# A change to a kernel

A Trainium2 kernel in Tile. Each change is traced through the code before it is run; then its result is given, and at the end why.

## The inputs

From the reference program:

~~~python
D_MODEL = 1024
BATCH = 1
SEQ = 512
DEPTH = 1
CHUNK = 128
RET_HEADS = 4
RET_DK = 128
RET_DV = 256
RET_QK_W = RET_HEADS * RET_DK
RET_V_W = RET_HEADS * RET_DV
SGU_GROUPS = 4
SGU_W = 1024
SGU_GW = SGU_W // SGU_GROUPS
D_FF = 2816
CONV_W = 3
ROPE_BASE = 10000.0
EPS = 1e-6
IN_SPLITS = (RET_QK_W, RET_QK_W, RET_V_W, RET_V_W, SGU_W, SGU_W, D_MODEL, D_MODEL)
IN_W = sum(IN_SPLITS)
HEAD_DIM = 64
A_HEADS = 8
A_KV_HEADS = 2
IDX_HEADS = 8
IDX_DIM = 64
TOPK_MAX = 256
B_HEADS = 8
B_KV_HEADS = 2
WINDOW = 128
Q_BLOCK = 128
D_FF_2 = 4 * D_MODEL
ROPE_THETA = 10000.0
RMS_EPS = 1e-6
LN_EPS = 1e-6
A_Q = A_HEADS * HEAD_DIM
A_KV = A_KV_HEADS * HEAD_DIM
IDX_Q = IDX_HEADS * IDX_DIM
B_Q = B_HEADS * HEAD_DIM
B_KV = B_KV_HEADS * HEAD_DIM
SPLIT_SIZES = (A_Q, A_KV, A_KV, IDX_Q, IDX_DIM, IDX_HEADS, B_Q, B_KV, B_KV, D_MODEL, D_MODEL)
D_IN = sum(SPLIT_SIZES)
_drawn_inputs = setup_inputs
def setup_inputs(seed=0):
    out = dict(first_inputs(seed))
    for name, value in second_inputs(seed + 1).items():
        if name != "x":
            out[name + "_2"] = value
    return out
def setup_inputs(seed=0):
    import zlib
    import numpy as np
    out = dict(_drawn_inputs(seed))
    spreads = {}
    factors = {'sgu_ln_b': 3.733,
     'b_spatial': 4.121,
     'conv_b': 3.042,
     'attn_norm_w_2': 8.0,
     'idx_k_norm_w_2': 8.0,
     'idx_k_norm_b_2': 8.0,
     'sinks_2': 41.012,
     'mlp_norm_w_2': 4.093,
     'final_norm_w_2': 8.05}
    for name, (base, spread) in spreads.items():
        noise = np.random.default_rng([zlib.crc32(name.encode()), seed]).standard_normal(out[name].shape)
        drawn = base * np.exp(spread * noise) if base else spread * noise
        out[name] = __import__('jax').numpy.asarray(drawn.astype(out[name].dtype))
    for name, factor in factors.items():
        out[name] = (out[name] * factor).astype(out[name].dtype)
    return out
~~~

## The kernel

This version passes the check below. Parts that the changes do not touch are left out, as marked.

~~~python
from contextlib import ExitStack
import concourse.bass as bass
import concourse.tile as tile
from concourse import mybir
from concourse._compat import with_exitstack
F32 = mybir.dt.float32
F32R = mybir.dt.float32r
AF = mybir.ActivationFunctionType
ALU = mybir.AluOpType
AX = mybir.AxisListType
PSUM = bass.MemoryType.PSUM
P = 128
T = 512
NT = 4
D = 1024
KD = 8
EPS = 1e-6
FF1 = 2816
NEG = -3.0e38
CUT = -3.2e38
GONE = -3.4e38
# ... lines 22 to 29 stand in the diff
]
COL_OFF = {}
_o = 0
for _n, _w in COLS:
    COL_OFF[_n] = _o
    _o += _w
NCOLS = _o
ROWS = [
    ("g_pre_mix", 1024), ("g_post_mix", 1024), ("g_pre_ffn", 1024), ("g_post_ffn", 1024),
    ("attn_norm_w_2", 1024), ("mlp_norm_w_2", 1024), ("final_norm_w_2", 1024), ("b_spatial", 512),
    ("idx_k_norm_w_2", 64), ("idx_k_norm_b_2", 64), ("sinks_2", 8), ("ret_decay_logit", 8),
]
ROW_OFF = {}
_o = 0
for _n, _w in ROWS:
    ROW_OFF[_n] = (_o, _w)
    _o += _w
NROWS = _o
# ... lines 48 to 76 stand in the diff
    tc: tile.TileContext,
    x_in, cols_in, rows_in, wsp_in, tabs1_in, tabs2_in,
    w_in, w_ret_o, w_sgu_o, w_out, w_up, w_down,
    w_in_2, w_branch_a_2, w_branch_b_2, w_out_2, w_up_2, w_down_2,
    out,
):
    nc = tc.nc
    ctx.enter_context(tc.manual_schedule())
# ... lines 85 to 87 left out
    big = ctx.enter_context(tc.tile_pool(name="big", bufs=13))
    wraw = ctx.enter_context(tc.tile_pool(name="wraw", bufs=NB_RAW))
    wsplit = ctx.enter_context(tc.tile_pool(name="wsplit", bufs=NB_SPLIT))
# ... lines 91 to 93 left out
    wv = Weave()
    def bigt(shape, name, dt=F32):
        return big.tile(shape, dt, tag="big", name=name)
    def tmp(shape, name, dt=F32):
        return tp.tile(shape, dt, tag="t4", name=name)
    def tmp2(shape, name, dt=F32):
        return tp2.tile(shape, dt, tag="t2", name=name)
    def ps(name="ps"):
        return pp.tile([P, 512], F32, tag="ps", name=name)
    def sm(w, name):
        return small.tile([P, 16], F32, tag="sm", name=name)[:, :w]
    def split(hi, lo, src, eng=None):
        nc.scalar.activation(hi, src, AF.Copy)
        (eng or nc.vector).tensor_tensor(lo, src, hi.bitcast(F32), ALU.subtract)
    plan = []
    def a_units(src, c0, nf):
        return [(src, 0, KD, c0 + f * P, P) for f in range(nf)]
    def b_units(src, c0, ncol=512, K=KD):
        nk = 1024 // ncol if ncol > 100 else KD
        return [(src, k0, nk, c0, ncol) for k0 in range(0, K, nk)]
    def down_units(src, K):
# ... lines 115 to 123 stand in the diff
    plan += a_units(w_in, 5120, 8)
    plan += a_units(w_ret_o, 0, 8)
    plan += down_units(w_out, KD)
    for f in range(22):
        plan += a_units(w_up, f * P, 1) + a_units(w_up, FF1 + f * P, 1)
    plan += down_units(w_down, 22)
    plan += b_units(w_in_2, 768) + b_units(w_in_2, 1280, 72)
    plan += b_units(w_in_2, 1352) + b_units(w_in_2, 1864, 256)
    plan += b_units(w_in_2, 0) + b_units(w_in_2, 512, 256)
    plan += a_units(w_in_2, 3144, 8)
    plan += [(w_branch_b_2, 0, 4, c * 256, 256) for c in range(4)]
    plan += a_units(w_in_2, 2120, 8)
    plan += [(w_branch_a_2, 0, 4, c * 256, 256) for c in range(4)]
    plan += down_units(w_out_2, KD)
    plan += a_units(w_up_2, 0, 32)
    plan += down_units(w_down_2, 32)
# ... lines 140 to 146 stand in the diff
                src, k0, nk, c0, ncol = plan[self.n_dma]
                t = wraw.tile([P, nk, ncol], F32, tag="wr", name="wr")
                nc.sync.dma_start(
                    out=t,
# ... lines 151 to 178 stand in the diff
        nc.tensor.matmul(q, lhs[1], rhs[0], start=False, stop=stop)
    class Act:
        def __init__(self, name, K):
            n = (K + 3) // 4
            self.hi = [bigt([P, 4, T], name + "h", F32R) for _ in range(n)]
            self.lo = [bigt([P, 4, T], name + "l", F32R) for _ in range(n)]
        def at(self, k, a, b):
# ... lines 186 to 207 stand in the diff
                            for k in range(K):
                                mm(q_[:, 256:], wslice(u_, k, 0, P), act.at(k, 256, T),
                                   k == 0, k == K - 1)
# ... lines 211 to 248 stand in the diff
                            wv.finish(pend[t])
                    for k in range(un[2]):
                        mm(qs[t][:, :ncol], act.at(un[1] + k, t * P, (t + 1) * P),
# ... lines 252 to 260 stand in the diff
        n = K // 2
        tail = []
        for kp in range(n):
            a = act_pair(kp)
            for c in range(2):
                u = W.take(units[2 * kp + c])
                if kp >= n - 2:
                    tail.append((kp, c, a, u))
                    continue
                for t in range(NT):
                    for k in range(2):
# ... lines 272 to 277 stand in the diff
                for kp, c_, a, u in tail:
                    if c_ != c:
                        continue
# ... lines 281 to 290 stand in the diff
    def gload(name, eng=None):
        t = gpool.tile([P, D], F32, tag="g", name="g")
        (eng or nc.gpsimd).dma_start(out=t, in_=rows(name))
        nc.vector.tensor_scalar(t, t, 32.0, None, op0=ALU.mult)
        return t
# ... lines 296 to 306 stand in the diff
    nc.scalar.activation(junk[:, 0:1], nhalf, AF.Gelu_apprx_tanh)
    x0 = [bigt([P, 2, D], "x0") for _ in range(2)]
    def load_x(t):
        nc.sync.dma_start(out=x0[t // 2][:, t % 2, :], in_=x_in[t * P:(t + 1) * P, :])
    load_x(0)
    g_pre = gload("g_pre_mix", nc.scalar)
    cols = const.tile([P, NCOLS], F32, name="cols")
    nc.scalar.dma_start(out=cols, in_=cols_in)
    load_x(1)
    W.pump(1)
    load_x(2)
    load_x(3)
    W.pump()
    wsp = const.tile([P, 512], F32, tag="wsp", name="wsp")
    nc.sync.dma_start(out=wsp, in_=wsp_in)
    tabs1 = const.tile([P, NT, 192], F32, tag="tabs", name="tabs1")
    nc.sync.dma_start(out=tabs1, in_=tabs1_in.rearrange("(t p) c -> p t c", p=P))
    dec = const.tile([P, 8], F32, name="dec")
    nc.sync.dma_start(out=dec, in_=rows("ret_decay_logit"))
    idxn = const.tile([P, 2, 64], F32, name="idxn")
    nc.sync.dma_start(out=idxn[:, 0, :], in_=rows("idx_k_norm_w_2"))
    nc.sync.dma_start(out=idxn[:, 1, :], in_=rows("idx_k_norm_b_2"))
    sinkb = const.tile([P, 8], F32, name="sinkb")
    nc.sync.dma_start(out=sinkb, in_=rows("sinks_2"))
# ... lines 331 to 336 stand in the diff
        nc.gpsimd.tensor_tensor(r, r, nhalf, ALU.pow)
        return r
    def rms(xt):
# ... lines 340 to 347 stand in the diff
        for half in range(2):
            q = ps()
            for i in range(4):
                k = half * 4 + i
                nc.tensor.transpose(q[:, i * P:(i + 1) * P], xn[:, k * P:(k + 1) * P], ident)
            sl = slice(t * P, (t + 1) * P)
            split(dst.hi[half][:, :, sl], dst.lo[half][:, :, sl], q.rearrange("p (a b) -> p a b", a=4))
    def transposes(q, src, n):
        for i in range(n):
            nc.tensor.transpose(q[:, i * P:(i + 1) * P], src[:, i * P:(i + 1) * P], ident)
    def rope(q, dst, H, hf, cos, sin, grouped=False):
        n = H * 2 * hf
        v = q[:, :n].rearrange("p (h s c) -> p h s c", h=H, s=2)
        ta, tb = tmp2([P, n], "rope"), tmp2([P, n], "rope")
        a, b = (i.rearrange("p (h s c) -> p h s c", h=H, s=2) for i in (ta, tb))
        nc.vector.tensor_tensor(a, v, cos[:, None, None, :].to_broadcast([P, H, 2, hf]), ALU.mult)
        for s in range(2):
            nc.vector.tensor_tensor(
                b[:, :, s, :], v[:, :, 1 - s, :],
                sin[:, s, :][:, None, :].to_broadcast([P, H, hf]), ALU.mult)
        if grouped:
# ... lines 369 to 382 stand in the diff
        y = tmp([P, D], "y")
        for c in range(2):
            sl = slice(c * 512, (c + 1) * 512)
# ... lines 386 to 399 stand in the diff
        st = sm(12, "bn")
        for i in range(2):
            nc.vector.bn_stats(st[:, i * 6:(i + 1) * 6], zrow(t)[:, i * 512:(i + 1) * 512])
# ... lines 403 to 413 stand in the diff
        nc.tensor.matmul(q, ones, wsp, start=True, stop=True)
        nc.scalar.activation(rb[:, 0, :], q, AF.Copy)
        sguT = Act("sgu", 8)
        state["sgu"] = sguT
        ad = tmp([P, 8, P], "ad")
        for ci in range(8):
            g = ci // 2
# ... lines 421 to 427 stand in the diff
            for n in range(NT):
                nc.tensor.matmul(
                    q[:, n * P:(n + 1) * P], zrow(n)[:, ci * P:(ci + 1) * P], wsp[:, g * P:(g + 1) * P],
                    start=True, stop=True)
            y = tmp2([P, T], "sg")
            nc.vector.scalar_tensor_tensor(
                y.rearrange("p (a b) -> p a b", a=4), q.rearrange("p (a b) -> p a b", a=4),
                col("sgu_ln_g", ci), ad[:, ci, :][:, None, :].to_broadcast([P, 4, P]),
# ... lines 436 to 449 stand in the diff
    def log_gamma():
        na = sm(8, "d1")
        nc.vector.tensor_scalar(na, dec, -1.0, None, op0=ALU.mult)
        nc.vector.tensor_tensor(na, na, dec, ALU.min)
        e = sm(8, "d2")
        nc.scalar.activation(e, na, AF.Exp)
        s = sm(8, "d3")
        nc.vector.tensor_scalar(s, e, 2.0, None, op0=ALU.add)
        nc.vector.reciprocal(s, s)
        nc.vector.tensor_tensor(s, s, e, ALU.mult)
        s2 = sm(8, "d4")
        nc.vector.tensor_tensor(s2, s, s, ALU.mult)
        p = sm(8, "d5")
# ... lines 463 to 468 left out
    def decay(hd):
        dd = tmp([P, 896], "dd")
        nc.gpsimd.iota(dd, [[1, 896]], base=-384, channel_multiplier=-1,
                       allow_small_or_imprecise_dtypes=True)
        a = tmp([P, 896], "arg")
        nc.vector.tensor_scalar(a, dd, 0.0, lg[:, 4 + hd:5 + hd], op0=ALU.min, op1=ALU.mult)
        nc.vector.tensor_scalar(dd, dd, 0.0, lg[:, hd:hd + 1], op0=ALU.max, op1=ALU.mult)
        nc.vector.tensor_tensor(a, dd, a, ALU.subtract)
        nc.scalar.activation(a, a, AF.Exp)
        return a
    qT = bigt([P, 4, T], "qT")
    def ret_rope(q, t, dst):
        tb = tmp2([P, 4, 2, 64], "rq")
        rope(q, tb, 4, 64, tabs1[:, t, 0:64], tabs1[:, t, 64:192].rearrange("p (s c) -> p s c", s=2))
        yield 1
        q2 = ps()
        transposes(q2, tb.rearrange("p h s c -> p (h s c)"), 4)
        nc.scalar.activation(
# ... lines 487 to 500 stand in the diff
                lambda t, q, c=c: nc.scalar.activation(
                    v[t // 2][:, t % 2, c * 512:(c + 1) * 512], q, AF.Copy))
    wv.finish(ropes)
    gT = [bigt([P, 4, T], "gT") for _ in range(2)]
    def gt(f):
        return gT[f // 4][:, f % 4, :]
    log_gamma()
    dense_a(a_units(w_in, 2048, 8), hT, lambda f, q: nc.scalar.activation(gt(f), q, AF.Silu))
    def retention(hd):
        U = decay(hd)
        yield 1
        sT = [tmp2([P, T], "sT") for _ in range(4)]
        for mc in range(4):
            q = ps()
            nc.tensor.matmul(q, kT[:, hd, mc * P:(mc + 1) * P], qT[:, hd, :], start=True, stop=True)
            o = 384 - 128 * mc
# ... lines 517 to 523 stand in the diff
                n = n2 * 2 + j
                for mc in range(4):
# ... lines 526 to 541 stand in the diff
                nc.tensor.transpose(q[:, n * P:(n + 1) * P], ob[n // 2][:, n % 2, c * P:(c + 1) * P], ident)
            f = hd * 2 + c
            nc.vector.tensor_tensor(gt(f), q, gt(f), ALU.mult)
    rets = [wv.spawn(retention(hd), lag=1 + 3 * hd) for hd in range(4)]
    def ev(f, q):
        s = tmp2([P, T], "sig")
        nc.scalar.activation(s, q, AF.Sigmoid)
        nc.gpsimd.tensor_tensor(m(f), m(f), s, ALU.mult)
    dense_a(a_units(w_in, 6144, 8), hT, ev)
    aT = [bigt([P, 4, T], "aT")]
    dense_a(a_units(w_in, 5120, 4), hT,
            lambda f, q: nc.scalar.activation(aT[0][:, f, :], q, AF.Sigmoid))
    wv.finish(rets)
    aT.append(bigt([P, 4, T], "aT"))
    oT_ = Act("osT", 8)
    def os_split(f):
        split(oT_.hi[f // 4][:, f % 4, :], oT_.lo[f // 4][:, f % 4, :], gt(f))
# ... lines 559 to 562 left out
    dense_a(a_units(w_in, 5120 + 512, 4), hT, ev)
    mT = Act("mT", 8)
    def ev(f, q):
# ... lines 566 to 568 left out
        split(mT.hi[f // 4][:, f % 4, :], mT.lo[f // 4][:, f % 4, :], a)
    g_post = gload("g_post_mix")
    g_ffn = gload("g_pre_ffn")
    dense_a(a_units(w_ret_o, 0, 8), oT_, ev)
    xs = [bigt([P, 2, D], "xs") for _ in range(2)]
    def xrow(t):
        return xs[t // 2][:, t % 2, :]
    for t in range(NT):
        nc.gpsimd.dma_start(out=xrow(t), in_=x_in[t * P:(t + 1) * P, :])
# ... lines 578 to 589 stand in the diff
            hid[fa] = [tmp2([P, T], "hid") for _ in range(2)]
        o = hid[fa][side]
        f = fa + 22 * side
        nc.scalar.activation(o, q, AF.Identity, bias=col("conv_b", f), scale=col("conv_w1", f))
        nc.vector.scalar_tensor_tensor(
            o[:, 1:], q[:, :T - 1], col("conv_w0", f), o[:, 1:], ALU.mult, ALU.add)
        nc.vector.scalar_tensor_tensor(
            o[:, :T - 1], q[:, 1:], col("conv_w2", f), o[:, :T - 1], ALU.mult, ALU.add)
        if side == 1:
# ... lines 599 to 621 stand in the diff
    norms = []
# ... lines 623 to 632 stand in the diff
    causal = const.tile([P, P], F32, name="causal")
    nc.gpsimd.memset(causal, 0.0)
    nc.gpsimd.affine_select(causal, causal, [[-1, P]], ALU.is_ge, NEG, 0, 1)
    band = const.tile([P, 256], F32, name="band")
    nc.gpsimd.memset(band, 0.0)
    nc.gpsimd.affine_select(band, band, [[-1, 256]], ALU.is_ge, MASKED, 128, 1)
    nc.gpsimd.affine_select(band, band, [[1, 256]], ALU.is_gt, MASKED, 0, -1)
    iqT, bqT, aqT = None, None, None
    keys = bigt([P, 4, T], "keys")
    ikT, bkT = keys[:, 0, :], keys[:, 1, :]
    vb = keys[:, 2, :].rearrange("p (t c) -> p t c", t=NT)
    wk_t = bigt([P, 2048], "work")
    work = wk_t[:, 0:1152]
    akT = wk_t[:, 1152:1664]
    iw = wk_t[:, 1664:1696].rearrange("p (t c) -> p t c", t=NT)
    va = const.tile([P, NT, P], F32, tag="wsp", name="va")
    vab = [va, vb]
    woff = [None, 0, 256, 640]
    def cs(t):
        return tabs2[:, t, 0:32], tabs2[:, t, 32:96].rearrange("p (s c) -> p s c", s=2)
    def q_rope(q, t, dst, scale, grouped):
        tb = tmp2([P, 8, 2, 32], "rq2")
        cos, sin = cs(t)
        rope(q, tb, 8, 32, cos, sin, grouped)
        yield 1
        q2 = ps()
        transposes(q2, tb.rearrange("p h s c -> p (h s c)"), 4)
        nc.scalar.activation(
            dst[:, :, t * P:(t + 1) * P], q2.rearrange("p (a b) -> p a b", a=4), AF.Copy, scale=scale)
    def kv(q, t, dst, vdst):
        nc.scalar.activation(vdst[:, t, :], q[:, P:2 * P], AF.Copy)
        tb = tmp2([P, 2, 2, 32], "rk2")
        cos, sin = cs(t)
        rope(q, tb, 2, 32, cos, sin)
        yield 1
        q2 = ps()
        transposes(q2, tb.rearrange("p h s c -> p (h s c)"), 1)
        nc.vector.tensor_copy(dst[:, t * P:(t + 1) * P], q2[:, :P])
    def ikw(q, t):
        nc.vector.tensor_scalar(iw[:, t, :], q[:, 64:72], (8.0 ** -0.5) * (64.0 ** -0.5), None, op0=ALU.mult)
        st = sm(6, "bnr")
        nc.vector.bn_stats(st, q[:, :64])
        mv = sm(2, "mvr")
        nc.vector.bn_aggr(mv, st[:, None, :])
        r = rpow(mv[:, 1:2], EPS, "rr")
        kk = tmp2([P, 5, 64], "ik")
        nc.vector.tensor_scalar(kk[:, 0, :], q[:, :64], mv[:, 0:1], r, op0=ALU.subtract, op1=ALU.mult)
# ... lines 680 to 691 left out
        yield 1
        q2 = ps()
        transposes(q2, kk[:, 3:5, :].rearrange("p a b -> p (a b)"), 1)
        nc.vector.tensor_copy(ikT[:, t * P:(t + 1) * P], q2[:, :P])
    def indexer(t):
        n = (t + 1) * P
        d = t * P
        wk = work[:, woff[t]:woff[t] + n]
        for hd in range(8):
            q = ps()
            lo = (hd % 2) * 64
            nc.tensor.matmul(q[:, :n], iqT[lo:lo + 64, hd // 2, t * P:(t + 1) * P], ikT[lo:lo + 64, :n],
                             start=True, stop=True)
            s = tmp2([P, T], "relu")
            nc.scalar.activation(s[:, :n], q[:, :n], AF.Relu)
            wt = iw[:, t, hd:hd + 1]
            if hd == 0:
                nc.vector.tensor_scalar(wk[:, :d], s[:, :d], wt, None, op0=ALU.mult)
# ... lines 710 to 723 stand in the diff
        qT, kT = ((aqT, akT), (bqT, bkT))[br]
        k0 = 0 if br == 0 else max(0, t - 1)
        nk = t + 1 - k0
        n = nk * P
        if br == 0:
            mask = band[:, P:] if t == 0 else work[:, woff[t]:woff[t] + n]
        else:
            mask = band[:, 256 - n:]
        if n > 256:
            pr = [tmp2([P, T], "pr") for _ in range(2)]
        else:
            pp_ = tmp2([P, 2, 256], "pr")
            pr = [pp_[:, i, :] for i in range(2)]
        mx = sm(2, "mx")
        for i in range(2):
            hd = 2 * j + i
            q = ps()
            lo = (hd // 4) * 64
            nc.tensor.matmul(q[:, :n], qT[lo:lo + 64, hd % 4, t * P:(t + 1) * P],
                             kT[lo:lo + 64, k0 * P:k0 * P + n], start=True, stop=True)
# ... lines 744 to 747 left out
        nm = sm(2, "nm")
        nc.vector.tensor_scalar(nm, mx, -1.0, None, op0=ALU.mult)
        sums = sm(2, "sums")
        for i in range(2):
            nc.scalar.activation(pr[i][:, :n], pr[i][:, :n], AF.Exp, bias=nm[:, i:i + 1],
                                 accum_out=sums[:, i:i + 1])
        if br == 1:
            es = sm(2, "es")
# ... lines 756 to 766 stand in the diff
            q = ps()
            for b in range(nb):
                for i in range(2):
                    s = (b * 2 + i) * P
                    nc.tensor.transpose(q[:, s:s + P], pr[i][:, (b0 + b) * P:(b0 + b + 1) * P], ident)
            o = tmp2([P, 2, 2, P], "pT")
# ... lines 773 to 793 stand in the diff
            lambda t, q: done["iq"].append(run(q_rope(q, t, iqT, 1.0, False))), halves=True, pend=norms)
    dense_b(b_units(w_in_2, 1280, 72), hT2, lambda t, q: done["ik"].append(run(ikw(q, t))))
    bqT = bigt([P, 4, T], "bqT")
    wv.finish(done["iq"])
    def index_all():
        yield 1
        for t in range(1, NT):
            yield from indexer(t)
    idx_task = wv.spawn(index_all())
    W.eng = nc.gpsimd
    dense_b(b_units(w_in_2, 1352), hT2,
            lambda t, q: done["bq"].append(run(q_rope(q, t, bqT, 0.125, True))))
    dense_b(b_units(w_in_2, 1864, 256), hT2,
            lambda t, q: done["bk"].append(run(kv(q, t, bkT, vab[1]))))
# ... lines 808 to 814 stand in the diff
            lambda t, q: done["ak"].append(run(kv(q, t, akT, vab[0]))))
    class Branch:
        def __init__(self, src):
            self.hi, self.lo = bigt([P, 4, T], "obh", F32R), bigt([P, 4, T], "obl", F32R)
            for j in range(4):
                split(self.hi[:, j, :], self.lo[:, j, :], src[:, j, :])
        def at(self, k, a, b):
            return self.hi[:, k, a:b], self.lo[:, k, a:b]
    def br_units(src):
        return [(src, 0, 4, c * 256, 256) for c in range(4)]
# ... lines 825 to 836 stand in the diff
    Ya = [bigt([P, 4, T], "Ya") for _ in range(2)]
    def ya(f):
        return Ya[f // 4][:, f % 4, :]
    dense_a(a_units(w_in_2, 2120, 8), hT2, lambda f, q: nc.scalar.activation(ya(f), q, AF.Copy))
    W.eng = nc.vector
    wv.finish([att, idx_task])
    for i in range(2):
        nc.scalar.activation(Ya[i], Ya[i], AF.Sigmoid)
    oa = Branch(oaT)
    state = {}
    def ev(f, q):
        if f % 4 == 0:
            state[f // 4] = bigt([P, 4, T], "mh", F32R), bigt([P, 4, T], "ml", F32R)
        nc.vector.tensor_tensor(ya(f), ya(f), q, ALU.mult)
        nc.gpsimd.tensor_tensor(ya(f), ya(f), y(f), ALU.add)
        h_, l_ = state[f // 4]
        split(h_[:, f % 4, :], l_[:, f % 4, :], ya(f))
    g_mlp = gload("mlp_norm_w_2")
    g_fin = gload("final_norm_w_2")
    dense_a(br_units(w_branch_a_2), oa, ev, K=4)
    def mix_pair(kp):
        h_, l_ = state[kp // 2]
        o = 2 * (kp % 2)
        return lambda k, a, b: (h_[:, o + k, a:b], l_[:, o + k, a:b])
    h3T = Act("h3T", KD)
    norms = []
    def fin(t, c, q2):
# ... lines 864 to 870 stand in the diff
        return u2[k // 4][:, k % 4, :] if k < 28 else u2[7 + k - 28]
    def relu2(f, q):
        if f < 28 and f % 4 == 0:
            u2.append(bigt([P, 4, T], "u2"))
        elif f >= 28:
            u2.append(tmp2([P, T], "u2"))
# ... lines 877 to 883 stand in the diff
        if c == 0:
            return
        r = rms(xrow(t))
        o = tmp([P, D], "o")
        nc.vector.scalar_tensor_tensor(o, xrow(t), r, g_fin, ALU.mult, ALU.mult)
        nc.sync.dma_start(out=out[t * P:(t + 1) * P, :], in_=o)
    down(w_down_2, 32, lazy(u2at, 16), fin)
_WEIGHTS = ["w_in", "w_ret_o", "w_sgu_o", "w_out", "w_up", "w_down",
            "w_in_2", "w_branch_a_2", "w_branch_b_2", "w_out_2", "w_up_2", "w_down_2"]
# ... lines 893 to 899 left out
def kernel(**inputs):
# ... lines 901 to 903 left out
    from concourse.bass_utils import run_bass_kernel_spmd as _run
# ... lines 905 to 907 left out
    rows = np.concatenate([a[n].reshape(1, -1) for n, w in ROWS], axis=1)
    wsp = a["w_spatial"].transpose(2, 0, 1).reshape(P, 512)
    feed = [("x", a["x"].reshape(T, D)), ("cols", cols), ("rows", rows), ("wsp", wsp),
            ("tabs1", _tables(128)), ("tabs2", _tables(64))]
    for n in _WEIGHTS:
        w = a[n]
        feed.append((n, w.reshape(w.shape[-2:])))
    nc = _bacc.Bacc("TRN2", target_bir_lowering=False, num_devices=1)
    arrays, args = {}, []
    for name, v in feed:
        v = np.ascontiguousarray(v)
        arrays[f"in_{name}_dram"] = v
        args.append(nc.dram_tensor(f"in_{name}_dram", v.shape, mybir.dt.from_np(v.dtype),
                                   kind="ExternalInput").ap())
    args.append(nc.dram_tensor("out_0_dram", (T, D), mybir.dt.float32, kind="ExternalOutput").ap())
# ... lines 923 to 926 left out
~~~

## The check

Each version is built for the chip and then run in the instruction-level simulator with its race detector on. The run must end, and the outputs must be finite and agree with the reference within bounds. A version can fail by a data race, a semaphore race, a deadlock, NaN or inf, wrong values, a read of memory that it has not written, or a refusal by the build. The simulator fills memory that was never written with NaN and refuses most reads of bytes that still belong to an earlier tile. Tile gives a tile its slot at its first write; tiles of one tag take their slots in the order in which the code first writes them, while other ready work may be reordered; a deadlock over slots is found when the kernel is built.

## Change 1, to the kernel above

~~~diff
--- before.py
+++ after.py
@@ -22,8 +22,9 @@
 MASKED = -1.0e30
 NB_RAW = 3
 NB_SPLIT = 5
-LEAD = 2
-SWA_PER = 2
+LEAD = 3
+SWA_EVERY = 0.8
+ATT_EVERY = 0.7
 COLS = [
     ("sgu_ln_g", 8), ("sgu_ln_b", 8),
     ("conv_w0", 44), ("conv_w1", 44), ("conv_w2", 44), ("conv_b", 44),
@@ -48,29 +49,39 @@
 class Weave:
     def __init__(self):
         self.tasks = []
+        self.cur = 1.0
+        self.inside = False
     def spawn(self, gen, lag=0):
         t = {"gen": gen, "cd": lag, "done": False}
         self.tasks.append(t)
         return t
+    def run(self, gen):
+        t = self.spawn(gen)
+        self._step(t)
+        if not self.inside:
+            t["cd"] += self.cur
+        return t
     def _step(self, t):
         try:
-            n = next(t["gen"])
-            t["cd"] = 1 if n is None else n
+            t["cd"] += next(t["gen"])
         except StopIteration:
             t["done"] = True
             self.tasks.remove(t)
-    def tick(self):
+    def tick(self, w=1.0):
+        self.inside = True
         for t in list(self.tasks):
             if t["done"]:
                 continue
-            t["cd"] -= 1
-            if t["cd"] <= 0:
+            t["cd"] -= w
+            if t["cd"] <= 1e-6:
+                t["cd"] = 0
                 self._step(t)
+        self.inside = False
     def finish(self, ts):
         if isinstance(ts, dict):
             ts = [ts]
         while any(not t["done"] for t in ts):
-            self.tick()
+            self.tick(0.5)
 @with_exitstack
 def tile_kernel(
     ctx: ExitStack,
@@ -115,9 +126,8 @@
         return [(src, k0, 2, c * 512, 512) for k0 in range(0, K, 2) for c in range(2)]
     plan += a_units(w_in, 3072, 8)
     plan += b_units(w_in, 4096) + b_units(w_in, 4608)
-    plan += b_units(w_in, 0)
+    plan += b_units(w_in, 0) + b_units(w_in, 512)
     plan += a_units(w_sgu_o, 0, 8)
-    plan += b_units(w_in, 512)
     plan += b_units(w_in, 1024) + b_units(w_in, 1536)
     plan += a_units(w_in, 2048, 8)
     plan += a_units(w_in, 6144, 8)
@@ -140,7 +150,7 @@
     class Stream:
         def __init__(self):
             self.raw, self.ready = {}, {}
-            self.n_dma = self.n_split = self.n_taken = self.n_done = 0
+            self.n_dma = self.n_hi = self.n_split = self.n_taken = self.n_done = 0
             self.eng = nc.vector
         def pump(self, limit=NB_RAW):
             while self.n_dma < len(plan) and self.n_dma - self.n_split < limit:
@@ -151,28 +161,38 @@
                     in_=src[k0 * P:(k0 + nk) * P, c0:c0 + ncol].rearrange("(k p) n -> p k n", p=P))
                 self.raw[self.n_dma] = t
                 self.n_dma += 1
-        def split_next(self, lead):
-            while (self.n_split < self.n_dma and self.n_split - self.n_done < NB_SPLIT
-                   and self.n_split < self.n_taken + lead):
-                _, _, nk, _, ncol = plan[self.n_split]
+        def flush(self):
+            while self.n_split < self.n_hi:
+                i = self.n_split
+                hi, lo = self.ready[i]
+                self.eng.tensor_tensor(lo, self.raw.pop(i), hi.bitcast(F32), ALU.subtract)
+                self.n_split += 1
+                self.pump()
+        def advance(self, lead):
+            self.flush()
+            while (self.n_hi < self.n_dma and self.n_hi - self.n_done < NB_SPLIT
+                   and self.n_hi < self.n_taken + lead):
+                _, _, nk, _, ncol = plan[self.n_hi]
                 hi = wsplit.tile([P, nk, ncol], F32R, tag="wh", name="wh")
                 lo = wsplit.tile([P, nk, ncol], F32R, tag="wl", name="wl")
-                split(hi, lo, self.raw.pop(self.n_split), self.eng)
-                self.ready[self.n_split] = (hi, lo)
-                self.n_split += 1
-                self.pump()
+                nc.scalar.activation(hi, self.raw[self.n_hi], AF.Copy)
+                self.ready[self.n_hi] = (hi, lo)
+                self.n_hi += 1
         def take(self, unit):
             assert plan[self.n_taken] == unit, (self.n_taken, plan[self.n_taken][1:], unit[1:])
             i = self.n_taken
             self.n_taken += 1
-            self.split_next(0)
+            if i >= self.n_hi:
+                self.advance(0)
+            if i >= self.n_split:
+                self.flush()
             return self.ready.pop(i)
         def done(self, n=1):
             self.n_done += n
     W = Stream()
-    def tick():
-        W.split_next(LEAD)
-        wv.tick()
+    def tick(w=1.0):
+        W.advance(LEAD)
+        wv.tick(w)
     def mm(q, lhs, rhs, start, stop):
         nc.tensor.matmul(q, lhs[0], rhs[0], start=start, stop=False)
         nc.tensor.matmul(q, lhs[0], rhs[1], start=False, stop=False)
@@ -186,22 +206,23 @@
             return self.hi[k // 4][:, k % 4, a:b], self.lo[k // 4][:, k % 4, a:b]
     def wslice(u, k, a, b):
         return u[0][:, k, a:b], u[1][:, k, a:b]
-    def dense_a(units, act, evac, cuts=(0,), K=KD, pend=None):
+    def dense_a(units, act, evac, first=0, K=KD, pend=None):
         fi = 0
-        first = cuts[0]
+        held = []
+        w = K / KD
         if pend:
             wv.finish(pend[:2])
-        held = []
         for un in units:
             u = W.take(un)
             for f in range(un[4] // P):
                 q = ps()
                 if len(held) < first:
+                    wv.cur = w / 2
                     for k in range(K):
                         mm(q[:, :256], wslice(u, k, f * P, (f + 1) * P), act.at(k, 0, 256),
                            k == 0, k == K - 1)
                     held.append((u, q))
-                    tick()
+                    tick(w / 2)
                     if len(held) == first:
                         wv.finish(pend)
                         for u_, q_ in held:
@@ -211,38 +232,27 @@
                             W.done()
                             evac(fi, q_)
                             fi += 1
-                            tick()
+                            tick(w / 2)
                     continue
+                wv.cur = w
                 for k in range(K):
                     mm(q, wslice(u, k, f * P, (f + 1) * P), act.at(k, 0, T), k == 0, k == K - 1)
                 if f == un[4] // P - 1:
                     W.done()
                 evac(fi, q)
                 fi += 1
-                tick()
+                tick(w)
     def dense_b(units, act, evac, halves=False, pend=None):
         ncol = units[0][4]
         qs = [None] * NT
-        if not halves:
+        us = []
+        groups = [(0, 1), (2, 3)] if halves else [(0, 1, 2, 3)]
+        for gi, g in enumerate(groups):
             for i, un in enumerate(units):
-                u = W.take(un)
-                for t in range(NT):
-                    if i == 0:
-                        qs[t] = ps()
-                    for k in range(un[2]):
-                        mm(qs[t][:, :ncol], act.at(un[1] + k, t * P, (t + 1) * P),
-                           wslice(u, k, 0, ncol), un[1] + k == 0, un[1] + k == KD - 1)
-                    if i == len(units) - 1:
-                        evac(t, qs[t])
-                W.done()
-                tick()
-            return
-        us = []
-        for h2 in range(2):
-            for i, un in enumerate(units):
-                if h2 == 0:
+                if gi == 0:
                     us.append(W.take(un))
-                for t in (2 * h2, 2 * h2 + 1):
+                wv.cur = len(g) * un[2] * max(ncol, 256) / 4096
+                for t in g:
                     if i == 0:
                         qs[t] = ps()
                         if pend:
@@ -252,9 +262,9 @@
                            wslice(us[i], k, 0, ncol), un[1] + k == 0, un[1] + k == KD - 1)
                     if i == len(units) - 1:
                         evac(t, qs[t])
-                if h2:
+                if gi == len(groups) - 1:
                     W.done()
-                tick()
+                tick(wv.cur)
     def down(src, K, act_pair, finish):
         units = down_units(src, K)
         q2 = [[ps(), ps()] for _ in range(NT)]
@@ -272,6 +282,7 @@
                         mm(q2[t][c], a(k, t * P, (t + 1) * P), wslice(u, k, 0, 512),
                            kp == 0 and k == 0, False)
                 W.done()
+                wv.cur = 1.0
                 tick()
         for t in range(NT):
             for c in range(2):
@@ -281,10 +292,11 @@
                     for k in range(2):
                         mm(q2[t][c], a(k, t * P, (t + 1) * P), wslice(u, k, 0, 512),
                            False, kp == n - 1 and k == 1)
+                wv.cur = 0.5
                 if t == NT - 1:
                     W.done(2)
                 finish(t, c, q2[t])
-                tick()
+                tick(0.5)
     def rows(name):
         o, w = ROW_OFF[name]
         return bass.AP(tensor=rows_in.tensor, offset=rows_in.offset + o, ap=[[0, P], [1, w]])
@@ -296,11 +308,7 @@
     def col(name, i, n=1):
         o = COL_OFF[name] + i
         return cols[:, o:o + n]
-    def run(gen, extra=1):
-        t = wv.spawn(gen)
-        wv._step(t)
-        t["cd"] += extra
-        return t
+    run = wv.run
     nhalf = const.tile([P, 1], F32, name="nhalf")
     nc.vector.memset(nhalf, -0.5)
     junk = const.tile([P, D], mybir.dt.bfloat16, name="junk")
@@ -331,6 +339,10 @@
     ident = const.tile([P, P], F32, name="ident")
     nc.gpsimd.memset(ident, 0.0)
     nc.gpsimd.affine_select(ident, ident, [[-1, P]], ALU.not_equal, 1.0, 0, 1)
+    ones = tmp2([P, P], "ones")
+    nc.vector.memset(ones, 1.0)
+    rb = tmp([P, 2, 512], "rb")
+    nc.gpsimd.dma_start(out=rb[:, 1, :], in_=rows("b_spatial"))
     def rpow(src, eps, name):
         r = sm(1, name)
         nc.gpsimd.tensor_scalar(r, src, eps, None, op0=ALU.add)
@@ -340,8 +352,9 @@
         ss = sm(1, "ss")
         nc.scalar.activation(junk, xt, AF.Square, accum_out=ss)
         return rpow(ss, D * EPS, "rstd")
-    def norm_T(t, xt, g, dst, lag=1):
+    def norm_T(t, xt, g, dst, lag=0.5):
         r = rms(xt)
+        yield lag
         xn = tmp([P, D], "xn")
         nc.vector.scalar_tensor_tensor(xn, xt, r, g, ALU.mult, ALU.mult)
         yield lag
@@ -369,14 +382,11 @@
             a, b = (i.rearrange("p (g j c) -> p g j c", g=2, j=4) for i in (ta, tb))
             dst = dst.rearrange("p (j g) s c -> p g j (s c)", g=2)
         nc.gpsimd.tensor_tensor(dst, a, b, ALU.add)
-    sums = {}
-    def post_norm(t, c, q, g):
-        if c == 0:
-            sums[t] = sm(2, "ss2")
-        ss = sums[t]
-        nc.scalar.activation(junk[:, :512], q[c], AF.Square, accum_out=ss[:, c:c + 1])
-        if c == 0:
-            return
+    def post_norm(t, q, g):
+        ss = sm(2, "ss2")
+        nc.scalar.activation(junk[:, :512], q[0], AF.Square, accum_out=ss[:, 0:1])
+        yield 99
+        nc.scalar.activation(junk[:, :512], q[1], AF.Square, accum_out=ss[:, 1:2])
         s1 = sm(1, "ss1")
         nc.gpsimd.tensor_tensor(s1, ss[:, 0:1], ss[:, 1:2], ALU.add)
         r = rpow(s1, D * EPS, "rstd2")
@@ -386,14 +396,26 @@
             nc.vector.scalar_tensor_tensor(y[:, sl], q[c], r, g[:, sl], ALU.mult, ALU.mult)
             eng = (nc.gpsimd, nc.vector)[c]
             eng.tensor_tensor(xrow(t)[:, sl], xrow(t)[:, sl], y[:, sl], ALU.add)
+        yield 0.5
+    def post_chain(norms, t, c, q, g, g_next, dst):
+        if c == 0:
+            def chain():
+                yield from post_norm(t, q, g)
+                yield from norm_T(t, xrow(t), g_next, dst)
+            norms.append(run(chain()))
+        else:
+            norms[t]["cd"] = 0
+            wv._step(norms[t])
+            norms[t]["cd"] += wv.cur
     hT = Act("hT", KD)
     norms = [run(norm_T(t, x0[t // 2][:, t % 2, :], g_pre, hT)) for t in range(NT)]
     wv.finish(norms[:2])
     uT = [bigt([P, 4, T], "uT") for _ in range(2)]
     dense_a(a_units(w_in, 3072, 8), hT,
             lambda f, q: nc.scalar.activation(uT[f // 4][:, f % 4, :], q, AF.Gelu_apprx_tanh),
-            cuts=(4,), pend=norms)
+            first=4, pend=norms)
     z = [bigt([P, 2, D], "z") for _ in range(2)]
+    znorms = []
     def zrow(t):
         return z[t // 2][:, t % 2, :]
     def z_norm(t):
@@ -403,11 +425,8 @@
         mv = sm(2, "mv")
         nc.vector.bn_aggr(mv, st.rearrange("p (a b) -> p a b", a=2))
         r = rpow(mv[:, 1:2], EPS, "rz")
+        yield 0.5
         nc.vector.tensor_scalar(zrow(t), zrow(t), mv[:, 0:1], r, op0=ALU.subtract, op1=ALU.mult)
-    ones = tmp2([P, P], "ones")
-    nc.vector.memset(ones, 1.0)
-    rb = tmp([P, 2, 512], "rb")
-    nc.gpsimd.dma_start(out=rb[:, 1, :], in_=rows("b_spatial"))
     state = {}
     def sgu():
         q = ps()
@@ -421,7 +440,8 @@
             nc.vector.scalar_tensor_tensor(
                 ad[:, ci, :], rb[:, 0, g * P:(g + 1) * P], col("sgu_ln_b", ci),
                 rb[:, 1, g * P:(g + 1) * P], ALU.mult, ALU.add)
-        yield 8
+        yield 10
+        wv.finish(znorms)
         for ci in range(8):
             g = ci // 2
             q = ps()
@@ -436,14 +456,14 @@
                 ALU.mult, ALU.add)
             nc.gpsimd.tensor_tensor(y, uT[ci // 4][:, ci % 4, :], y, ALU.mult)
             split(sguT.hi[ci // 4][:, ci % 4, :], sguT.lo[ci // 4][:, ci % 4, :], y)
-            if ci % 3 == 2:
+            if ci % 2 == 1:
                 yield 1
     sgu_task = run(sgu())
     for c in range(2):
         def ev(t, q, c=c):
             nc.scalar.activation(zrow(t)[:, c * 512:(c + 1) * 512], q, AF.Gelu_apprx_tanh)
             if c == 1:
-                z_norm(t)
+                znorms.append(run(z_norm(t)))
         dense_b(b_units(w_in, 4096 + c * 512), hT, ev)
     lg = const.tile([P, 8], F32, name="lg")
     dd = None
@@ -487,14 +507,14 @@
             dst[:, :, t * P:(t + 1) * P], q2.rearrange("p (a b) -> p a b", a=4), AF.Copy)
     ropes = []
     dense_b(b_units(w_in, 0), hT, lambda t, q: ropes.append(run(ret_rope(q, t, qT))))
+    kT = bigt([P, 4, T], "kT")
+    dense_b(b_units(w_in, 512), hT, lambda t, q: ropes.append(run(ret_rope(q, t, kT))))
     wv.finish(sgu_task)
     sguT = state["sgu"]
     M = [bigt([P, 4, T], "M") for _ in range(2)]
     def m(f):
         return M[f // 4][:, f % 4, :]
     dense_a(a_units(w_sgu_o, 0, 8), sguT, lambda f, q: nc.vector.tensor_copy(m(f), q))
-    kT = bigt([P, 4, T], "kT")
-    dense_b(b_units(w_in, 512), hT, lambda t, q: ropes.append(run(ret_rope(q, t, kT))))
     v = [bigt([P, 2, D], "v") for _ in range(2)]
     for c in range(2):
         dense_b(b_units(w_in, 1024 + c * 512), hT,
@@ -517,7 +537,7 @@
             nc.vector.scalar_tensor_tensor(
                 sT[mc], q, float(P) ** -0.5, U[:, o:o + T], ALU.mult, ALU.mult)
         yield 1
-        ob = [tmp2([P, 2, 256], "ob") for _ in range(2)]
+        qs, rs, mvs = [], [], []
         for n2 in range(2):
             q = ps()
             for j in range(2):
@@ -526,16 +546,20 @@
                     nc.tensor.matmul(
                         q[:, j * 256:(j + 1) * 256], sT[mc][:, n * P:(n + 1) * P],
                         v[mc // 2][:, mc % 2, hd * 256:(hd + 1) * 256], start=(mc == 0), stop=(mc == 3))
-            for j in range(2):
-                n = n2 * 2 + j
                 qq = q[:, j * 256:(j + 1) * 256]
                 st = sm(6, "bnr")
                 nc.vector.bn_stats(st, qq)
                 mv = sm(2, "mvr")
                 nc.vector.bn_aggr(mv, st[:, None, :])
-                r = rpow(mv[:, 1:2], EPS, "rr")
-                nc.vector.tensor_scalar(ob[n2][:, j, :], qq, mv[:, 0:1], r, op0=ALU.subtract, op1=ALU.mult)
-        yield 2
+                qs.append(qq)
+                mvs.append(mv)
+                rs.append(rpow(mv[:, 1:2], EPS, "rr"))
+        yield 1
+        ob = [tmp2([P, 2, 256], "ob") for _ in range(2)]
+        for n in range(4):
+            nc.vector.tensor_scalar(ob[n // 2][:, n % 2, :], qs[n], mvs[n][:, 0:1], rs[n],
+                                    op0=ALU.subtract, op1=ALU.mult)
+        yield 1
         for c in range(2):
             q = ps()
             for n in range(NT):
@@ -578,12 +602,25 @@
     h2T = Act("h2T", KD)
     norms = []
     def fin(t, c, q2):
-        post_norm(t, c, q2, g_post)
-        if c:
-            norms.append(run(norm_T(t, xrow(t), g_ffn, h2T, 3)))
+        post_chain(norms, t, c, q2, g_post, g_ffn, h2T)
     down(w_out, KD, lambda kp: lambda k, a, b: mT.at(2 * kp + k, a, b), fin)
+    def lazy(get, n):
+        made = {}
+        def make(kp):
+            if kp < n and kp not in made:
+                s = bigt([P, 2, 2, T], "ls", F32R)
+                for k in range(2):
+                    split(s[:, 0, k, :], s[:, 1, k, :], get(2 * kp + k))
+                made[kp] = lambda k, a, b: (s[:, 0, k, a:b], s[:, 1, k, a:b])
+        def pair(kp):
+            make(kp)
+            make(kp + 1)
+            return made[kp]
+        pair.make = make
+        return pair
     act = [bigt([P, 4, T], "act") for _ in range(6)]
     hid = {}
+    lz = lazy(lambda k: act[k // 4][:, k % 4, :], 11)
     def conv(f, q):
         fa, side = f // 2, f % 2
         if side == 0:
@@ -599,23 +636,12 @@
             a, b = hid.pop(fa)
             nc.scalar.activation(a, a, AF.Gelu_apprx_tanh)
             nc.gpsimd.tensor_tensor(act[fa // 4][:, fa % 4, :], a, b, ALU.mult)
+            if fa == 18:
+                lz.make(0)
     units = []
     for f in range(22):
         units += a_units(w_up, f * P, 1) + a_units(w_up, FF1 + f * P, 1)
-    dense_a(units, h2T, conv, cuts=(4,), pend=norms)
-    def lazy(get, n):
-        made = {}
-        def make(kp):
-            if kp < n and kp not in made:
-                s = bigt([P, 2, 2, T], "ls", F32R)
-                for k in range(2):
-                    split(s[:, 0, k, :], s[:, 1, k, :], get(2 * kp + k))
-                made[kp] = lambda k, a, b: (s[:, 0, k, a:b], s[:, 1, k, a:b])
-        def pair(kp):
-            make(kp)
-            make(kp + 1)
-            return made[kp]
-        return pair
+    dense_a(units, h2T, conv, first=4, pend=norms)
     g_post1 = gload("g_post_ffn")
     g_att = gload("attn_norm_w_2")
     state = {}
@@ -623,10 +649,8 @@
     def fin(t, c, q2):
         if t == 0 and c == 0:
             state["hT2"] = Act("hT2", KD)
-        post_norm(t, c, q2, g_post1)
-        if c:
-            norms.append(run(norm_T(t, xrow(t), g_att, state["hT2"], 3)))
-    down(w_down, 22, lazy(lambda k: act[k // 4][:, k % 4, :], 11), fin)
+        post_chain(norms, t, c, q2, g_post1, g_att, state["hT2"])
+    down(w_down, 22, lz, fin)
     hT2 = state["hT2"]
     tabs2 = const.tile([P, NT, 96], F32, tag="tabs", name="tabs2")
     nc.gpsimd.dma_start(out=tabs2, in_=tabs2_in.rearrange("(t p) c -> p t c", p=P))
@@ -710,14 +734,14 @@
                 nc.vector.scalar_tensor_tensor(wk[:, d:], s[:, d:n], wt, causal, ALU.mult, ALU.add)
             else:
                 nc.vector.scalar_tensor_tensor(wk, s[:, :n], wt, wk, ALU.mult, ALU.add)
-            if hd % 4 == 3:
-                yield 1
+            if hd % 2 == 1:
+                yield 0.5
         for rnd in range(16):
             m8 = sm(8, "m8")
             nc.vector.max(m8, wk)
             nc.vector.match_replace(wk, m8, wk, GONE)
-            if rnd % 4 == 3:
-                yield 1
+            if rnd % 2 == 1:
+                yield 0.5
         nc.vector.tensor_scalar(wk, wk, CUT, MASKED, op0=ALU.is_gt, op1=ALU.mult)
     def attend(br, t, j, oT):
         g = j // 2
@@ -756,11 +780,12 @@
             nc.vector.tensor_tensor(es, sinkb[:, 2 * j:2 * j + 2], nm, ALU.add)
             nc.scalar.activation(es, es, AF.Exp)
             nc.vector.tensor_tensor(sums, sums, es, ALU.add)
+        yield 0.5
         rs = sm(2, "rs")
         nc.vector.reciprocal(rs, sums)
         for i in range(2):
             nc.vector.tensor_scalar(pr[i][:, :n], pr[i][:, :n], rs[:, i:i + 1], None, op0=ALU.mult)
-        yield 1
+        yield 0.5
         pT = {}
         for b0 in range(0, nk, 2):
             nb = min(2, nk - b0)
@@ -773,21 +798,20 @@
             nc.scalar.activation(o[:, :nb].rearrange("p b i t -> p (b i t)"), q[:, :nb * 2 * P], AF.Copy)
             for b in range(nb):
                 pT[b0 + b] = o[:, b]
-        yield 1
+        yield 0.5
         q = ps()
         for i in range(2):
             for b in range(nk):
                 nc.tensor.matmul(q[i * 64:(i + 1) * 64, :P], vab[br][:, k0 + b, g * 64:(g + 1) * 64],
                                  pT[b][:, i, :], start=(b == 0), stop=(b == nk - 1))
         nc.vector.tensor_copy(oT[:, j, t * P:(t + 1) * P], q[:, :P])
-    def stagger(gens, per=1):
+    def stagger(gens, every):
         live = []
-        for i, g_ in enumerate(gens):
-            live.append(run(g_, 0))
-            if i % per == per - 1:
-                yield 1
+        for g_ in gens:
+            live.append(run(g_))
+            yield every
         while any(not t["done"] for t in live):
-            yield 1
+            yield 0.5
     done = {"iq": [], "ik": [], "bq": [], "bk": [], "aq": [], "ak": []}
     iqT = bigt([P, 4, T], "iqT")
     dense_b(b_units(w_in_2, 768), hT2,
@@ -808,7 +832,7 @@
     obT = bigt([P, 4, T], "obT")
     aqT = bigt([P, 4, T], "aqT")
     wv.finish(done["bk"])
-    swa = wv.spawn(stagger([attend(1, t, j, obT) for t in range(NT) for j in range(4)], SWA_PER))
+    swa = wv.spawn(stagger([attend(1, t, j, obT) for t in range(NT) for j in range(4)], SWA_EVERY))
     dense_b(b_units(w_in_2, 0), hT2,
             lambda t, q: done["aq"].append(run(q_rope(q, t, aqT, 0.125, True))))
     dense_b(b_units(w_in_2, 512, 256), hT2,
@@ -825,12 +849,11 @@
     Y = [bigt([P, 4, T], "Y") for _ in range(2)]
     def y(f):
         return Y[f // 4][:, f % 4, :]
-    dense_a(a_units(w_in_2, 3144, 4), hT2, lambda f, q: nc.scalar.activation(y(f), q, AF.Copy))
+    dense_a(a_units(w_in_2, 3144, 8), hT2, lambda f, q: nc.scalar.activation(y(f), q, AF.Copy))
     wv.finish([swa] + done["aq"] + done["ak"])
     ob = Branch(obT)
     oaT = bigt([P, 4, T], "oaT")
-    att = wv.spawn(stagger([attend(0, t, j, oaT) for t in range(NT) for j in range(4)], 1))
-    dense_a(a_units(w_in_2, 3144 + 512, 4), hT2, lambda f, q: nc.scalar.activation(y(f + 4), q, AF.Copy))
+    att = wv.spawn(stagger([attend(0, t, j, oaT) for t in range(NT) for j in range(4)], ATT_EVERY))
     for i in range(2):
         nc.scalar.activation(Y[i], Y[i], AF.Sigmoid)
     dense_a(br_units(w_branch_b_2), ob, lambda f, q: nc.vector.tensor_tensor(y(f), y(f), q, ALU.mult), K=4)
@@ -864,7 +887,7 @@
         sl = slice(c * 512, (c + 1) * 512)
         nc.vector.tensor_tensor(xrow(t)[:, sl], xrow(t)[:, sl], q2[c], ALU.add)
         if c:
-            norms.append(run(norm_T(t, xrow(t), g_mlp, h3T, 2)))
+            norms.append(run(norm_T(t, xrow(t), g_mlp, h3T)))
     down(w_out_2, KD, mix_pair, fin)
     u2 = []
     def u2at(k):
@@ -877,7 +900,7 @@
         s = tmp2([P, T], "r2")
         nc.scalar.activation(s, q, AF.Relu)
         (nc.vector if f % 2 else nc.gpsimd).tensor_tensor(u2at(f), s, s, ALU.mult)
-    dense_a(a_units(w_up_2, 0, 32), h3T, relu2, cuts=(4,), pend=norms)
+    dense_a(a_units(w_up_2, 0, 32), h3T, relu2, first=4, pend=norms)
     def fin(t, c, q2):
         sl = slice(c * 512, (c + 1) * 512)
         nc.vector.tensor_tensor(xrow(t)[:, sl], xrow(t)[:, sl], q2[c], ALU.add)
~~~

### Trace

1. Hunks in order.
 - `LEAD` 2→3; `SWA_PER` is replaced by `SWA_EVERY` and `ATT_EVERY`.
 - `Weave` gets fractional ticks, `cur`, `inside` and `run`.
 - `plan` moves `b_units(w_in, 512)` ahead of `w_sgu_o`.
 - `Stream` writes hi in `advance` and lo in `flush` (tags `wr`, `wh`, `wl`).
 - `dense_a`, `dense_b` and `down` use weighted ticks.
 - `ones` (t2) and `rb` (t4) move earlier. `norm_T` becomes a finer generator, `post_norm` and `z_norm` become generators, and `post_chain` joins `post_norm` and `norm_T`.
 - `kT` moves up. Retention holds two PSUM tiles across a yield.
 - `lazy` moves up, with `lz.make(0)` at `fa == 18` (tag `big`).
 - `indexer` and `attend` yield more often, and `stagger` is paced.
 - The two 4-unit `dense_a` calls on columns 3144 and 3144+512 become one 8-unit call ahead of `wv.finish([swa] ...)` (tag `big`: `Y[1]`).

2. Stream: can a unit be taken before its lo half exists? `take` runs `advance(0)` if `i >= self.n_hi`, then `flush()` if `i >= self.n_split`. First trip: i=0, n_hi=0, so hi is written, then lo, then the unit is popped. `raw` never exceeds three tiles because `pump` tests `n_dma - n_split`. With four units held (`first=4`, or the tail of `down`), n_hi − n_done < 5 still admits the fifth. The plan order (0, 512, `w_sgu_o`, 1024, 1536) matches the calls. Closed.

3. `wv.finish(znorms)` runs inside the `sgu` generator. Would a nested tick call `next` on a running generator? Only if some znorm were unfinished. `sgu` starts with cd = 10 + 1 = 11. The eight z ticks leave 3. The znorms start with cd 0.5 + 1, drop to 0.5 after the last z tick and finish on tick 1 of `b_units(w_in, 0)`. `sgu` resumes on tick 3 of that call, so `finish` makes no tick. Closed by two ticks.

4. `kT` earlier, tag `big`, 13 slots. hT 4, uT 2, z 2, sguT 4 and qT 1 make 13, so `kT` needs a release. `sgu` steps on ticks 3 and 4 of the q projection and ticks 1 and 2 of the k projection, so its last reads of uT and z are issued before the rope tasks of `kT` write it. No instruction waits on a later one. Closed.

5. `post_chain`: all eight PSUM tiles belong to `q2`. Chain 0 reads both its tiles when c == 1 and transposes several half ticks later, when the readers of `q2[0]` are already issued. `norms[t]` is indexed in append order. Closed.

6. Retention: the second half's matmuls now follow `bn_stats` of the first half in the same bank. The Trainium skill's PSUM page says TensorE and VectorE on one bank and quadrant collide, but the dependency tracker orders accesses within one tensor by bank. The first group is complete before the second one's `start=True`, so clearing its bits loses nothing. The small-pool and t2 counts rest on left-out lines.

7. `lz.make(0)` at `fa == 18`: h2T 4, act[0..4] 5, xs 2 and ls 1 make 12, then act[5] makes 13. The next `ls` waits for h2T, whose last matmuls are all issued before `down`. Closed.

8. Indexer against attention. `finish(done["iq"])` makes no tick, because the `tick(2.0)` after the 72-column unit already ends those tasks. `ikw` tasks stand at cd 1 and finish on the next tick, ahead of `idx_task` in the list; `indexer(1)` starts only one tick later. Each indexer takes 12 steps, one per tick: indexer 1 ends at tick 14, indexer 2 at 26, indexer 3 at 38. `att` starts at about tick 30 and reaches t=3 after twelve starts, later than 38, with half-weight ticks delaying it further. Mask reads follow their writes.

9. The merged `dense_a(a_units(w_in_2, 3144, 8), ...)`: does `Y[1]` have a slot? `y(f)` is `Y[f // 4]`, so f=4 makes the first write of `Y[1]`, through `nc.scalar.activation(y(f), q, AF.Copy)`. Ticks since `idx_task`: 4 (bq) + 2 (bk) + 2 (finish) + 4 (aq) + 2 (ak) + 4 (f=0..3) = 18. Tiles of tag `big` held then:
 - hT2: 4, read again by the 2120 projection.
 - xs: 2, updated later by `fin`.
 - keys: 1 and work: 1, both read by later attention.
 - iqT: 1, read by indexer 3 at ticks 26 to 29.
 - bqT: 1, read by sliding-window attends up to the sixteenth.
 - obT: 1, first written by the first attend (started at about tick 9), read by `Branch(obT)`.
 - aqT: 1, written by the rope tasks of the aq projection, read by `att`.
 - Y[0]: 1, written at f=0.
 The sum is 13, which is `bufs=13`. `Y[1]` is the fourteenth.

10. Can any of these be released before f=4's copy? `swa` starts one attend per full tick from tick 9, so ten have started by tick 18; the other six, with their bqT reads and `AF.Exp` on ScalarE, are issued after the copy. The rest of indexer 2 and indexer 3 lie after it too, each head with `AF.Relu` on ScalarE draining its PSUM tile. The Trainium skill's TensorE page calls ScalarE strict FIFO, so with the issue order kept, the blocked copy stops those Exps and Relus. Without them PSUM tiles and scores are not drained, and the matmuls that would end the reads of bqT and iqT cannot all run. The copy waits for a release that waits behind the copy.

11. Does the earlier arrangement agree with the count? There only f=0..3 ran before `wv.finish([swa] ...)`, giving exactly 13 with `Y[0]`. `Y[1]` was written after bqT, iqT and obT had lost their last readers. The count agrees with a full pool.

12. One route out remains: reordering might let the later ScalarE work pass the blocked copy, since Exp and Relu need no `big` slot. The kernel enters `tc.manual_schedule()` and paces its own issue order, so kept order is the likelier reading. Steps 2 to 8 show no earlier fault. The forecast is a cycle over the `big` slots at the first write of `Y[1]`, reported when the kernel is built.

Verdict before the run: it deadlocks (chance of passing: 10 in 100).

### Result

The version deadlocked.

~~~text
DeadlockException: Deadlock detected!
Tile wr_7970 (needed by I-7971, InstDMACopy from kernel.py::159) is waiting for a slot of tag 'wr' (without tag= or offset=, a tile's tag is its name) of pool 'wraw' (bufs=3); all of that tag's slots are held by wr_7747, wr_7824, wr_7897.
Tile Y_7555 (needed by I-7895, InstActivation from kernel.py::852) is waiting for a slot of tag 'big' of pool 'big' (bufs=13); all of that tag's slots are held by Y_7554, aqT_7007, bqT_6626, hT2h_6022, hT2h_6023, hT2l_6024, hT2l_6025, iqT_6247, keys_6244, obT_7006, work_6245, xs_3312, xs_3313.
If the tiles on a line above must be live at the same time, raise bufs= for their tag or give some of them another tag.
  line 946, in kernel: with _tile.TileContext(nc) as tc:
~~~

## Trying a fix

Step 9 found this fault: `Y_7555` is the fourteenth `big` tile while `Y_7554` and twelve others hold `bufs=13`. The `wr` line names a further waiting tile. The merged 8-unit call set it off; a repair that moves this write must put `Y[1]` after `finish([swa] ...)` and `Branch(obT)`.

~~~diff
--- before.py
+++ after.py
@@ -850,9 +850,10 @@
     def y(f):
         return Y[f // 4][:, f % 4, :]
-    dense_a(a_units(w_in_2, 3144, 8), hT2, lambda f, q: nc.scalar.activation(y(f), q, AF.Copy))
+    dense_a(a_units(w_in_2, 3144, 4), hT2, lambda f, q: nc.scalar.activation(y(f), q, AF.Copy))
     wv.finish([swa] + done["aq"] + done["ak"])
     ob = Branch(obT)
     oaT = bigt([P, 4, T], "oaT")
     att = wv.spawn(stagger([attend(0, t, j, oaT) for t in range(NT) for j in range(4)], ATT_EVERY))
+    dense_a(a_units(w_in_2, 3144 + 512, 4), hT2, lambda f, q: nc.scalar.activation(y(f + 4), q, AF.Copy))
     for i in range(2):
         nc.scalar.activation(Y[i], Y[i], AF.Sigmoid)
~~~

Finishing `swa` takes about sixteen half ticks, carrying `idx_task` past step 28, its last reads of `iqT` and `keys`. Those two, `bqT` and `obT` then release four slots for `obh`, `obl`, `Y[1]` and `oaT`: thirteen again. The remaining risk is tag `t2`: later attends may hold eight `pr` and `pT` tiles at once, and that pool's size is left out. A pass is likely. Chance of passing: 82 in 100.

The patched version passed the check.

The run confirms that thirteen `big` slots suffice with `Y[1]` written after `Branch(obT)`, and that no second fault shows; the patched version was not run on a chip. The `t2` risk, a guess at a left-out pool size, did not come true. Two points of the try are off. The last reads of `iqT` by `idx_task` are issued at its step 29, not 28, and finishing `swa` reaches about step 34, so the release still comes in time. The write of `Y[1]` also need not follow `Branch(obT)`: once `swa` is finished, `iqT`, `bqT` and `keys` free three slots, enough by count for `Y[1]`, `obh` and `obl`. The patch cures the fault. It gives up the merged call's second four units as work over `finish([swa] ...)`. Raising `bufs=13` was another place, with its space unshown.

## Why change 1 failed

The rule comes from the code and the message: a tile takes its slot at its first write, and with every `big` slot held, that write needs a release that does not wait behind it. Before the change, `wv.finish([swa] ...)` and `Branch(obT)` stood ahead of the first write of `Y[1]`. The blocked ScalarE chain of step 10 remains likely, since no chain is printed.

On a chip. The build stops while the instructions are being ordered, so no program exists and nothing reaches a chip.

The trace in hindsight. The forecast was right. Step 9 decided it: its thirteen holders and its 18 ticks recount. Step 10's ten started attends, ticks 9 to 18, also recount.

Step 10 is loose on one point: all eight heads of indexer 2 are issued at ticks 14 to 17, so after the copy only its remaining rounds and its mask are left, and the later `AF.Relu` work is that of indexer 3 alone.

Step 12 guessed that kept issue order was the likelier reading; the result settles that no reordering freed a slot. The `wr` wait was not foreseen. Step 6 left its small-pool and t2 counts to left-out lines; the patched version passed, so neither pool blocks there.

To carry over. When a change moves a tile's first write ahead of a `finish`, or stretches a task that reads another tile of that tag, list the live tiles at that write against `bufs`, and check that each needed release is issued before it.
